# Gated delta-rule and softmax-attention branches, gated, merged and projected

A Trainium2 kernel in Tile, and a series of changes to it. Each change is traced through the code, then its result is given.

The kernel normalises 256 tokens, projects them with `proj_t` and `proj_n`, and splits fp32 operands into `hi` and `lo` halves so that TensorE can accumulate the partial products in PSUM. The list `ORDER` fixes the projection blocks, and `tick()`, called between groups of matmuls, advances generators in `Queue` objects that emit the smaller stages: scores, `inverse`, `solve`, `attend` and the weight sums. A yielded wait of 0.5 lasts one tick, so the waits place each stage in the code order. SBUF tiles of pool `big` mostly share tags with one slot each, and a new tile of a tag gets the slot when every access to the former one is done. Data dependencies are tracked per access and become semaphores, except between two matmuls or PE transposes, while instructions without `pin` may be reordered.

## The inputs

The reference program's inputs, by name, type and shape:

~~~text
x: float32 [1, 256, 2048]
pre_norm_w: float32 [1, 2048]
w_in: float32 [1, 2048, 12304]
conv_w: float32 [1, 4, 3072]
a_log: float32 [1, 8]
dt_bias: float32 [1, 8]
gdn_norm_w: float32 [1, 128]
w_branch_a: float32 [1, 1024, 2048]
w_branch_b: float32 [1, 1024, 2048]
w_out: float32 [1, 2048, 2048]
post_norm_w: float32 [1, 2048]
~~~

## The kernel

This version passes the check below. Parts that the changes do not touch are left out, as marked.

~~~python
from contextlib import ExitStack
import concourse.bass as bass
import concourse.tile as tile
from concourse import mybir
from concourse.masks import make_identity
from concourse._compat import with_exitstack
F32 = mybir.dt.float32
F32R = mybir.dt.float32r
BF16 = mybir.dt.bfloat16
AF = mybir.ActivationFunctionType
ALU = mybir.AluOpType
AX = mybir.AxisListType
P = 128
EPS = 1e-6
NEG = -1e30
WARM = 2
WARM2 = 1
STATS = 1, 2, 4, 5
PG_WAIT = 3.5
PGT_WAIT = 1
D_WAIT = 6.5
SC_WAIT = 4
T_WAIT = (5, 4, 4, 4)
M_WAIT = 2
W_WAIT = 5
L_WAIT = 6
LC_WAIT = 5.5
INV = (0.56, 2)
SLOW = 8
V_WAIT1 = 3
V_WAIT2 = 6
SV_WAIT = 1
OS_WAIT = 3
A_WAIT1 = 1.5
A_WAIT2 = 1.5
A_WAIT3 = 5
A_WAIT4 = 1
G_WAIT = (4, 5)
ORDER = (
    "q0 mv0 zg0 q1 kq2 kq3 zg1 v0 v1 v2 ga0 zm0 zm1 mv1 v3 mk0 mk1 mk2 mk3 ga1 ga2 ua0 ua1"
).split()
class Halves:
    def __init__(self, *halves):
        self.halves = halves
    def __getitem__(self, i):
        p, k, *rest = i
        n = self.halves[0].shape[1]
        first = k.start if isinstance(k, slice) else k
        o = first // n * n
        k = slice(k.start - o, k.stop - o) if isinstance(k, slice) else k - o
        return self.halves[first // n][(p, k, *rest)]
class Queue:
    def __init__(self):
        self.items = []
        self.wait = 0.0
    def add(self, gen):
        self.items.append(gen)
    def tick(self):
        self.wait -= 0.5
        while self.items and self.wait <= 1e-6:
            try:
                self.wait += next(self.items[0])
            except StopIteration:
                self.items.pop(0)
        if not self.items:
            self.wait = 0.0
    def drain(self):
        while self.items:
            self.tick()
@with_exitstack
# ... lines 71 to 85 left out
):
    nc = tc.nc
    B, S, D = x.shape
    NT = S // P
    KT = D // P
    H = a_log.shape[1]
    HD = gdn_norm_w.shape[1]
    GW = H * HD
    NTAP = conv_w.shape[1]
    assert B == 1 and NT == 2 and HD == P and H == 8
    xf = x.rearrange("b s d -> (b s) d")
    of = out.rearrange("b s d -> (b s) d")
# ... lines 98 to 101 left out
    CQ, CK, CV, CZ = 0, GW, 2 * GW, 3 * GW
    CMQ = 4 * GW + 2 * H
    CMK, CMV, CMZ = CMQ + GW, CMQ + 2 * GW, CMQ + 3 * GW
    CGA = CMQ + 4 * GW
    CGB = CGA + D
    cst = ctx.enter_context(tc.tile_pool(name="cst", bufs=1))
    big = ctx.enter_context(tc.tile_pool(name="big", bufs=1))
    wraw = ctx.enter_context(tc.tile_pool(name="wraw", bufs=3))
    wspl = ctx.enter_context(tc.tile_pool(name="wspl", bufs=3))
    wk = ctx.enter_context(tc.tile_pool(name="wk", bufs=2))
    dram = ctx.enter_context(tc.tile_pool(name="dram", bufs=1, space=bass.MemoryType.DRAM))
    early = ExitStack()
    wf = early.enter_context(tc.tile_pool(name="wf", bufs=8))
    acc = ctx.enter_context(tc.tile_pool(name="acc", bufs=4, space=bass.MemoryType.PSUM))
    aux = ctx.enter_context(tc.tile_pool(name="aux", bufs=4, space=bass.MemoryType.PSUM))
    def acc_tile(name):
        return acc.tile([P, 512], F32, tag="acc", name=name)
    def aux_tile(name):
        return aux.tile([P, 512], F32, tag="aux", name=name)
    gq, vq, mq = Queue(), Queue(), Queue()
    aq, bq = Queue(), Queue()
    after = [0]
    extra = []
    held = []
    def tick():
        after[0] -= 0.5
        for q in (gq, vq, mq, *(() if held else (aq, bq)), *extra):
            q.tick()
    pin = tc.keep_in_program_order
    def mm(*args, **kwargs):
        return pin(nc.tensor.matmul(*args, **kwargs))
    def tr(*args):
        return pin(nc.tensor.transpose(*args))
    NCV = 3 * GW // P
    nba = 2 * H
    ZG = (0, 348, 696, GW + nba)
    ZW, ZBA = ZG[3] - ZG[2], GW - ZG[2]
    nrow = cst.tile([KT, P], F32, name="nrow")
    rawk = [big.tile([P, KT // 2, 512], F32, tag=f"g{i}", name=f"rawf_k{i}") for i in range(2)]
    ones = cst.tile([P, P], F32, name="ones")
    nc.vector.memset(ones, 1.0)
    warm = aux_tile("warm")
    for i in range(WARM):
        mm(warm[:, :P], ones, ones, start=True, stop=True)
    pfirst = [acc_tile(f"a_k0_{m}") for m in range(4)]
    zeros = rawk[1][:, KT // 2 - 1]
    nc.vector.memset(zeros, 0.0)
    mm(pfirst[0], ones, zeros, start=True, stop=False)
    nc.scalar.dma_start(rawk[0][:, 0, :P], w_in[:P, CK : CK + P])
    nc.scalar.dma_start(nrow, pre_norm_w.rearrange("o (k p) -> (o k) p", p=P))
    prow = big.tile([P, P], F32, tag="ga", name="prow")
    xall = big.tile([P, NT, D], F32, tag="u1", name="x")
    xs = [xall[:, t, :] for t in range(NT)]
    for c in range(KT // 2):
        for t in range(NT):
            cs = slice(c * 256, (c + 1) * 256)
            nc.sync.dma_start(xs[t][:, cs], xf[t * P : (t + 1) * P, cs])
        for k in range(2 * c, 2 * c + 2):
            c0 = 0 if k else P
            nc.sync.dma_start(rawk[k // 8][:, k % 8, c0:], w_in[k * P : (k + 1) * P, CK + c0 : CK + 512])
    ident = cst.tile([P, P], F32, name="ident")
    make_identity(nc, ident)
    rstd = cst.tile([P, NT], F32, name="rstd")
    epst = cst.tile([P, 1], F32, name="epst")
# ... lines 166 to 170 left out
    adrow = cst.tile([1, nba], F32, name="adrow")
    nc.sync.dma_start(adrow[:, :H], a_log)
    nc.sync.dma_start(adrow[:, H:], dt_bias)
    mask_t = cst.tile([P, P], F32, name="mask_t")
# ... lines 175 to 178 left out
    tri_u = cst.tile([P, P], F32, name="tri_u")
# ... lines 180 to 183 left out
    mask_m = cst.tile([P, 2 * P], F32, name="mask_m")
# ... lines 185 to 194 left out
    xps = [cst.tile([P, NTAP - 1 + S], F32, name=f"xp_{i}") for i in range(3)]
# ... lines 196 to 199 left out
    def split(raw, shape, name):
        splits[0] += 1
        pool = fourth[0] if fourth and splits[0] % 4 == 0 else wspl
        hi = pool.tile(shape, F32R, tag="hi", name=f"hi_{name}")
        lo = pool.tile(shape, F32R, tag="lo", name=f"lo_{name}")
        nc.scalar.copy(hi, raw)
        nc.vector.tensor_tensor(lo, raw, hi.bitcast(F32), op=ALU.subtract)
        return hi, lo
    ncol = cst.tile([P, KT], F32, name="ncol")
    hT = Halves(*(big.tile([P, KT // 2, 2 * S], F32R, tag=f"hT{i}", name=f"hT_{i}") for i in range(2)))
    ssx = cst.tile([P, NT, 4], F32, name="ssx")
# ... lines 211 to 218 left out
    def turned(c, pt):
        hi = wspl.tile([P, 2, 512], F32R, tag="hi", name=f"hi_k0_{c}")
        lo = wspl.tile([P, 2, 512], F32R, tag="lo", name=f"lo_k0_{c}")
        for i in range(2):
            k = 2 * c + i
            pr, raw = pt[i], rawk[k // 8][:, k % 8]
            begin = 0 if k else P
            if k == 0:
                pin(nc.scalar.copy(hi[:, i, :P], raw[:, :P]))
                pin(nc.vector.tensor_tensor(lo[:, i, :P], raw[:, :P], hi[:, i, :P].bitcast(F32), op=ALU.subtract))
            pin(nc.scalar.activation(hT[:, k, :S], pr, AF.Copy, scale=ncol[:, k : k + 1]))
            pin(nc.scalar.copy(hi[:, i, begin:], raw[:, begin:]))
            pin(
                nc.vector.scalar_tensor_tensor(
                    hT[:, k, S:], pr, ncol[:, k : k + 1], hT[:, k, :S].bitcast(F32), op0=ALU.mult, op1=ALU.subtract
                )
            )
            pin(
                nc.vector.tensor_tensor(
                    lo[:, i, begin:], raw[:, begin:], hi[:, i, begin:].bitcast(F32), op=ALU.subtract
                )
            )
            parts.append((hi[:, i], lo[:, i]))
    def stats(c):
        cs = slice(c * 512, (c + 1) * 512)
        for t in range(NT):
            j0 = wk.tile([P, 512], BF16, tag="jy", name=f"jx_{c}_{t}")
# ... lines 246 to 253 left out
    nrstd = cst.tile([P, NT], F32, name="nrstd")
    qscale = cst.tile([P, NT], F32, name="qscale")
    dgs = [wf.tile([P, P], F32, tag="f256", name=f"dg_{t}") for t in range(NT)]
    def root():
        pin(nc.scalar.activation(rstd, rstd, AF.Sqrt, bias=epst, scale=1.0 / D))
    def factors():
        pin(nc.vector.reciprocal(rstd, rstd))
        pin(nc.vector.tensor_scalar_mul(nrstd, rstd, -1.0))
        pin(nc.vector.tensor_scalar_mul(qscale, rstd, float(HD) ** -0.5))
        for t in range(NT):
            pin(nc.vector.tensor_scalar_mul(dgs[t], ident, rstd[:, t : t + 1]))
# ... lines 265 to 300 left out
    rrow = cst.tile([P, S], F32, name="rrow")
# ... lines 302 to 305 left out
    pcol = cst.tile([P, P], F32, name="pcol")
# ... lines 307 to 310 left out
    nad = cst.tile([P, nba], F32, name="nad")
    nc.vector.tensor_copy(nad, pcp[:, P : P + nba])
    na, dtb = nad[:, :H], nad[:, H:]
    def proj_t(col, name):
        pts = [acc_tile(f"a_{name}_{m}") for m in range(2)]
        for kb in range(2):
            raw = wraw.tile([P, 8, 256], F32, tag="raw", name=f"raw_{name}_{kb}")
            nc.sync.dma_start(
                raw, w_in[kb * 1024 : (kb + 1) * 1024, col : col + 256].rearrange("(k p) c -> p k c", p=P)
            )
            for m in range(2):
                hi, lo = split(raw[:, :, m * P : (m + 1) * P], [P, 8, P], f"{name}_{kb}_{m}")
                for k0 in range(0, 8, 2):
                    ks = range(k0, k0 + 2)
                    for kk in ks:
                        k = kb * 8 + kk
                        mm(pts[m], hi[:, kk, :], hT[:, k, :], start=(k == 0), stop=False)
                    for kk in ks:
                        k = kb * 8 + kk
                        mm(pts[m][:, :S], lo[:, kk, :], hT[:, k, :S], start=False, stop=(k == KT - 1))
                    if k0 % 4 == 2:
                        tick()
        return pts
    def proj_n(w, col, stat, nk, name, width=512, bank=acc_tile):
        pts = [bank(f"a_{name}_{t}")[:, :width] for t in range(NT)]
        for kb in range(nk // 4):
            raw = wraw.tile([P, 4, width], F32, tag="raw", name=f"raw_{name}_{kb}")
            nc.sync.dma_start(raw, w[kb * 512 : (kb + 1) * 512, col : col + width].rearrange("(k p) c -> p k c", p=P))
            for u in range(2):
                hi, lo = split(raw[:, 2 * u : 2 * u + 2, :], [P, 2, width], f"{name}_{kb}_{u}")
                for kk in range(2):
                    k = kb * 4 + u * 2 + kk
                    for t in range(NT):
                        sh = stat[:, k, t * P : (t + 1) * P]
                        sl = stat[:, k, S + t * P : S + (t + 1) * P]
                        mm(pts[t], sh, hi[:, kk, :], start=(k == 0), stop=False)
                        mm(pts[t], sh, lo[:, kk, :], start=False, stop=False)
                        mm(pts[t], sl, hi[:, kk, :], start=False, stop=(k == nk - 1))
                    tick()
        return pts
    beta = cst.tile([P, NT, H], F32, name="beta")
    gcol = cst.tile([P, NT, H], F32, name="gcol")
    gx = cst.tile([P, H], F32, name="gx")
    dec = big.tile([P, H, 3 * P], F32, tag="u1", name="dec")
# ... lines 355 to 357 left out
    def decays():
        pbt = [pt[:, ZBA:ZW] for pt in pzg]
        zz = cst.tile([P, NT, H], F32, name="zz")
        sp = cst.tile([P, NT, H], F32, name="sp")
# ... lines 362 to 391 left out
        grs = cst.tile([nba, P], F32, name="grs")
        nc.vector.tensor_copy(grs, pgt[0:nba, :P])
        g_d = dram.tile([nba, P], F32, name="g_d")
        nc.gpsimd.dma_start(g_d, grs)
        grow = big.tile([P, NT, H, P], F32, tag="z0", name="grow")
# ... lines 397 to 421 left out
        one = wk.tile([P, 2], F32, tag="mx", name="one")
        pin(nc.vector.memset(one, 1.0))
        identity.append(big.tile([P, 16, 64], F32, tag="tv", name="tv"))
# ... lines 425 to 440 left out
    def halves(pt, name):
        y = wf.tile([P, S], F32, tag="f256", name=f"y_{name}")
        nc.scalar.copy(y, pt[:, S:])
        nc.vector.tensor_tensor(y, pt[:, :S], y, op=ALU.add)
        return y
    def conv_silu(y, m, late=None):
        xp = xps[xpi[0] % 3]
        xpi[0] += 1
# ... lines 449 to 458 left out
    HG = H // 2
    gsl, gvt = [], []
    for g in range(2):
        gt = big.tile([P, HG * 6 * P + NT * HG * P], F32, tag=f"g{g}", name=f"gdn_{g}")
        gsl.append(gt[:, : HG * 6 * P].rearrange("p (h n) -> p h n", h=HG))
        gvt.append(gt[:, HG * 6 * P :].rearrange("p (t h e) -> p t h e", t=NT, h=HG))
    def sl(h):
        return gsl[h // HG][:, h % HG, :]
    def vt(t, h):
        return gvt[h // HG][:, t, h % HG, :]
    nrm = cst.tile([P, 2, NT, H], F32, name="nrm")
    ssk, ssq = nrm[:, 0], nrm[:, 1]
    cj = cst.tile([P, NT, H], F32, name="cj")
    sk = cst.tile([P, NT, H], F32, name="sk")
    ssoo = cst.tile([P, NT, H], F32, name="ssoo")
    fo = cst.tile([P, NT, H], F32, name="fo")
    l_d = dram.tile([4, H, 64, 64], F32, name="l_d")
    t_d = dram.tile([4, H, 64, 64], F32, name="t_d")
    sc_left = [H]
    def score_pair(h, kT, qT):
        kqs = []
        for m in range(2):
            kq = big.tile([P, 2, 2 * S], F32R, tag=("tt", "tw")[m], name=f"kq_{h + m}")
# ... lines 482 to 491 left out
        for m in range(2):
            for t in range(NT):
                i = 2 * m + t
                jq = wk.tile([P, P], BF16, tag="jq", name=f"jq_{h + m}_{t}")
# ... lines 496 to 506 left out
    def scores(h, kq):
# ... lines 508 to 513 left out
        jk = wk.tile([P, P], BF16, tag="jk", name=f"jk_{h}")
# ... lines 515 to 544 left out
    def lazily(make):
        made = []
        def get():
            if not made:
                made.append(make())
            return made[0]
        return get
    def zm_tile():
        assert not decaying
        return big.tile([P, H // 2, NT, 2 * P], F32, tag="z0", name="zm")
    z_tiles = {
        "zg": lazily(lambda: big.tile([P, NT, GW], F32, tag="z2", name="zg")),
# ... lines 557 to 559 left out
    def gate_columns(n, t, c0, c1):
        if n == "zm":
            return zm()[:, c0 // S : c1 // S, t, :]
        return zg()[:, t, c0:c1]
    def silu_out(n, c0, c1, pts):
        for t in range(NT):
            pin(
                nc.scalar.activation(
                    gate_columns(n, t, c0, c1), pts[t][:, : c1 - c0], AF.Silu, scale=rstd[:, t : t + 1]
                )
            )
    def silu_gate(n, c):
        c0, c1 = (ZG[c], ZG[c + 1]) if n == "zg" else (c * 512, (c + 1) * 512)
        silu_out(n, c0, c1, proj_n(w_in, {"zg": CZ, "zm": CMZ}[n] + c0, hT, KT, f"{n}{c}", c1 - c0))
    kTs = [[] for _ in range(H // 2)]
    def keys(p):
        pk = proj_t(CK + 2 * p * P, f"k{2 * p}")
        kTs[p] += [halves(pk[m], f"k{2 * p + m}") for m in range(2)]
        for m in range(2):
            conv_silu(kTs[p][m], H + 2 * p + m)
    def queries(p):
        h = 2 * p
        pq = proj_t(CQ + h * P, f"q{h}")
        qTs = [halves(pq[m], f"q{h + m}") for m in range(2)]
        for m in range(2):
            conv_silu(qTs[m], h + m)
        gq.add(score_pair(h, kTs[p], qTs))
        if p == H // 2 - 1:
            gq.add(inverse())
            gq.add(solve())
    inv = []
    def inverse():
        lc = big.tile([P, 64, 64], F32, tag="u1", name="lc")
        (tv,) = identity
        tw = big.tile([P, 16, 64], F32, tag="tw", name="tw")
        rows = [slice(16 * r, 16 * r + 16) for r in range(4)]
        yield 0.5
        for js in rows:
            nc.gpsimd.dma_start(lc[0:32, js], l_d.rearrange("b h j i -> (b h) j i")[:, js])
        def copy(r, g):
            pin(nc.scalar.copy(lc[32 * g : 32 * g + 32, rows[r]], lc[0:32, rows[r]]))
        yield LC_WAIT
        for g in range(1, 4):
            copy(0, g)
        for j in range(63):
            if j < 48 and j % 16 in (4, 7, 10):
                copy(j // 16 + 1, (j % 16 - 1) // 3)
            n, r = j // 4 + 1, 63 - j
            pin(
                nc.vector.tensor_tensor(
                    tw[:, :n, :r],
                    lc[:, j : j + 1, j + 1 :].to_broadcast([P, n, r]),
                    tv[:, :n, j : j + 1].to_broadcast([P, n, r]),
                    op=ALU.mult,
                )
            )
            pin(nc.vector.tensor_tensor(tv[:, :n, j + 1 :], tv[:, :n, j + 1 :], tw[:, :n, :r], op=ALU.subtract))
            yield INV[after[0] > 0]
        for g in range(4):
            pin(
                nc.gpsimd.dma_start(
                    t_d.rearrange("b h (c g) i -> g (b h) c i", g=4)[g], tv[32 * g : 32 * g + 32]
                )
            )
        while vq.items or v_left[0]:
            yield 0.5
        for t, tag in enumerate(("tt", "tw")):
            tl = big.tile([P, H, P], F32, tag=tag, name=f"inv_{t}")
            inv.append(tl)
            nc.gpsimd.memset(tl[64:P, :, 0:64], 0.0)
            for p_ in range(2):
                ps = slice(p_ * 64, p_ * 64 + 64)
                pin(nc.gpsimd.dma_start(tl[ps, :, ps], t_d[2 * t + p_].rearrange("h c i -> c h i")))
        yield L_WAIT
        lo_, hi_ = slice(0, 64), slice(64, 128)
        tmp = big.tile([P, NT, H, 64], F32, tag="tv", name="tmp")
        def blocks(name):
            pts = [aux_tile(f"{name}_{t}") for t in range(NT)]
            return [pt.rearrange("p (h c) -> p h c", h=H) for pt in pts]
        pb = blocks("tl")
        for t in range(NT):
            for h in range(H):
                tr(pb[t][lo_, h, :], inv[t][lo_, h, 0:64], ident[lo_, lo_])
            nc.scalar.copy(tmp[lo_, t], pb[t][lo_])
        yield SV_WAIT
        pb = blocks("ltl")
        for t in range(NT):
            for h in range(H):
                mm(pb[t][hi_, h, :], sl(h)[lo_, t * 4 * P + 64 : t * 4 * P + 128], tmp[lo_, t, h], start=True, stop=True)
            nc.scalar.copy(tmp[hi_, t], pb[t][hi_])
        yield SV_WAIT
        pb = blocks("tlt")
        for t in range(NT):
            for h in range(H):
                mm(pb[t][lo_, h, :], tmp[hi_, t, h], inv[t][hi_, h, 64:128], start=True, stop=True)
            nc.vector.tensor_scalar_mul(inv[t][lo_, :, 64:128], pb[t][lo_], -1.0)
        yield SV_WAIT
    def moved(blocks, back, name, writer=nc.gpsimd):
        n = blocks.shape[1] // 4
        d = dram.tile([4, P, n], F32, name=f"{name}_d")
        pin(writer.dma_start(d.rearrange("i (r j) x -> (i r) (j x)", j=4), blocks))
        pin(nc.gpsimd.dma_start(back.rearrange("p (i x) -> p i x", i=4), d.rearrange("i k x -> k i x")))
    def v_tok(h, vTs):
        yield V_WAIT1
        tl = big.tile([P, 2, 4 * P], F32, tag="tt", name=f"vx_{h}")
        blocks = tl[:, 0].rearrange("p (j m t c) -> p m t j c", j=4, m=2, t=NT)
        for m in range(2):
            nc.vector.transpose(blocks[:, m], vTs[m].rearrange("p (t r j) -> p t j r", t=NT, j=4))
        moved(tl[:, 0], tl[:, 1], f"vx_{h}")
        yield V_WAIT2
        while sc_left[0]:
            yield 1
        back = tl[:, 1].rearrange("p (i m t c) -> p t m i c", i=4, m=2, t=NT)
        for t in range(NT):
            pin(
                nc.vector.tensor_tensor(
                    gvt[h // HG][:, t, h % HG : h % HG + 2, :].rearrange("p m (i c) -> p m i c", i=4),
                    back[:, t],
                    sk[:, t, h : h + 2].unsqueeze(2).unsqueeze(3).to_broadcast([P, 2, 4, 32]),
                    op=ALU.mult,
                )
            )
    v_left = [H // 2]
    def values(p):
        h = 2 * p
        pv_ = proj_t(CV + h * P, f"v{h}")
        vTs = [halves(pv_[m], f"v{h + m}") for m in range(2)]
        for m in range(2):
            conv_silu(vTs[m], 2 * H + h + m)
        vq.add(v_tok(h, vTs))
        v_left[0] -= 1
        after[0] = SLOW
    ga_ = big.tile([P, D // 512, NT, 512], F32, tag="ga", name="ga")
    spare = ga_[:, D // 512 - 1].rearrange("p t n -> p (t n)")
    def ga(c, t):
        return ga_[:, c, t, :]
    def free_tile(shape, dtype, tag, name):
        gq.drain()
        return big.tile(shape, dtype, tag=tag, name=name)
    gb_tile = lazily(lambda: free_tile([P, D // 512, NT, 512], F32, "g1", "gb"))
    obs = []
    def ob_tile():
        while not obs:
            gq.tick()
        return obs[0]
    def gate_place(n, c, t):
        return ga(c, t) if n == "ga" else gb_tile()[:, c, t, :]
    def sigmoid_gate(n, col, c):
        pts = proj_n(w_in, col + c * 512, hT, KT, f"{n}{c}")
        for t in range(NT):
            nc.scalar.activation(gate_place(n, c, t), pts[t], AF.Sigmoid, scale=rstd[:, t : t + 1])
    oaT = [None]
    oas, tqs = [], []
    formed = []
    sq = Queue()
    extra.append(sq)
    def block(w, c, h, x):
        return w[h * 512 : (h + 1) * 512, (c + x) * 512 : (c + x + 1) * 512].rearrange("(k p) c -> p k c", p=P)
    def fetch(tq, w, c, order):
        for i in order:
            nc.gpsimd.dma_start(tq[i], block(w, c, *((0, 0), (1, 1), (0, 1))[i]))
    def weight_sums(tq, w, c, wait):
        yield wait
        for o, a in ((0, 2), (1, 0)):
            for u in range(2):
                us = slice(2 * u, 2 * u + 2)
                pin(nc.vector.tensor_tensor(tq[o][:, us], tq[o][:, us], tq[a][:, us], op=ALU.add))
                yield 1
            if o == 0:
                nc.gpsimd.dma_start(tq[2], block(w, c, 1, 1), accum_op=ALU.add)
        formed.append(True)
    def prepare(tq, w, c, order):
        fetch(tq, w, c, order)
        formed.clear()
        sq.add(weight_sums(tq, w, c, T_WAIT[len(tqs)]))
        tqs.append(tq)
    def product(a, raw, banks, first, name):
        for u in range(2):
            hi, lo = split(raw[:, 2 * u : 2 * u + 2, :], [P, 2, 512], f"{name}_{u}")
            for kk in range(2):
                k = 2 * u + kk
                for (ah, al), pt, new in zip(a, banks, first):
                    mm(pt, ah[:, k], hi[:, kk, :], start=(new and k == 0), stop=False, skip_group_check=True)
                    mm(pt, ah[:, k], lo[:, kk, :], start=False, stop=False, skip_group_check=True)
                    mm(pt, al[:, k], hi[:, kk, :], start=False, stop=(k == 3), skip_group_check=True)
                tick()
    def quarters(x):
        def quarter(t, h):
            ks = slice(4 * h, 4 * h + 4)
            return x[:, ks, t * P : (t + 1) * P], x[:, ks, S + t * P : S + (t + 1) * P]
        return quarter
    def load(w, h, c, name):
        raw = wraw.tile([P, 4, 512], F32, tag="raw", name=f"raw_{name}{c}_{h}")
        nc.sync.dma_start(raw, w[h * 512 : (h + 1) * 512, c * 512 : (c + 1) * 512].rearrange("(k p) c -> p k c", p=P))
        return raw
    def seven(quarter, s_, tq, w, c, banks, name, fill=lambda i: None, done=lambda b: None):
        c11, c12, c21, c22 = banks
        s5 = tq[0][:, 0]
# ... lines 758 to 781 left out
    def steps(*fs):
        for f in fs:
            yield 0.5
            f()
    def later(f):
        yield 1
        f()
    def branch_pair(i):
        c = 2 * i
        while not oas:
            sq.tick()
            gq.tick()
        if i:
            bq.drain()
        if not fourth:
            aq.drain()
            early.close()
            fourth.append(ctx.enter_context(tc.tile_pool(name="wx", bufs=1)))
        c11, c12, c21, c22 = (acc_tile(f"a_ua{c}_{n}") for n in ("11", "12", "21", "22"))
        place = {id(c11): (c, 0), id(c12): (c + 1, 0), id(c21): (c, 1), id(c22): (c + 1, 1)}
        def done(b):
            cc, t = place[id(b)]
            nc.vector.tensor_tensor(ga(cc, t), ga(cc, t), b, op=ALU.mult)
        gate = gate_beside(*(("ga", 3, CGA), ("gb", 0, CGB))[i])
        def beside(j):
            if j == 3:
                if i == 0:
                    z = [z_tile(k, "ua2") for k in range(3)]
                    prepare(z, wa, 2, (0, 1, 2))
                else:
                    gb23 = gb_tile()[:, 2:4].rearrange("p c t n -> p (c t) n")
                    prepare((gb23, z_tile(0, "ub"), z_tile(2, "ub")), wb, 0, (0, 2, 1))
            gate(j)
        seven(quarters(oaT[0]), oas, tqs[-1], wa, c, (c11, c12, c21, c22), f"ua{c}", fill=beside, done=done)
        if i == 1:
            iq.add(input_sums())
    def gate_beside(n, g, col):
        quarter = quarters(hT)
        pts = [aux_tile(f"a_{n}{g}_{t}") for t in range(NT)]
        def gate(h):
            raw = load(w_in[:, col : col + D], h, g, n)
            product([quarter(0, h), quarter(1, h)], raw, pts, [h == 0] * 2, f"{n}{g}_{h}")
            if h == 3:
                for t in range(NT):
                    nc.scalar.activation(gate_place(n, g, t), pts[t], AF.Sigmoid, scale=rstd[:, t : t + 1])
        return gate
    def z_tile(i, name):
        return big.tile([P, 4, 512], F32, tag=f"z{i}", name=f"tq_{name}_{i}")
# ... lines 830 to 832 left out
    def sum_tiles(name):
        tls = [big.tile([P, 2, 4, P], F32R, tag=tg, name=f"{name}_{tg}") for tg in ("tt", "tw", "tv")]
        last = [wk.tile([P, 4, P], F32R, tag="s", name=f"{name}4_{p}") for p in ("hi", "lo")]
        return [tl[:, 0] for tl in tls] + last[:1], [tl[:, 1] for tl in tls] + last[1:]
    def input_sums():
        hi, lo = sum_tiles("obs")
        l = big.tile([P, 4, 4, P], F32, tag="z1", name="obs_f")
        l = [l[:, i] for i in range(4)]
        quarter = quarters(obs[0])
        def whole(o, t, h):
            a, b = (x.bitcast(F32) for x in quarter(t, h))
            nc.vector.tensor_tensor(l[o], a, b, op=ALU.add)
        def less(o, a, b):
            nc.vector.tensor_tensor(l[o], l[a], l[b], op=ALU.subtract)
        def part(i):
            nc.scalar.copy(hi[i], l[i])
            nc.vector.tensor_tensor(lo[i], l[i], hi[i].bitcast(F32), op=ALU.subtract)
# ... lines 850 to 869 left out
    def solve():
        oT = big.tile([P, H, 2 * S], F32R, tag="u1", name="oaT")
# ... lines 872 to 885 left out
        def normed(t, oz):
            pso = [aux_tile(f"so_{t}_{g}") for g in range(2)]
            for g, ps in enumerate(pso):
                for hh in range(4):
                    h = g * 4 + hh
                    o_ = slice(hh * P, (hh + 1) * P)
                    if t == 0:
                        mm(ps[:, o_], sl(h)[:, 2 * P : 3 * P], vt(0, h), start=True, stop=True)
                    else:
                        mm(ps[:, o_], sl(h)[:, 3 * P : 4 * P], vt(0, h), start=True, stop=False)
                        mm(ps[:, o_], sl(h)[:, 5 * P : 6 * P], vt(1, h), start=False, stop=True)
            for g, ps in enumerate(pso):
                for hh in range(4):
                    h = g * 4 + hh
                    jq = wk.tile([P, P], BF16, tag="jq", name=f"jo_{t}_{h}")
                    nc.scalar.activation(
                        jq, ps[:, hh * P : (hh + 1) * P], AF.Square, accum_out=ssoo[:, t, h : h + 1]
                    )
                yield 0.5
            nc.vector.tensor_scalar(
                fo[:, t, :], ssq[:, t, :], EPS, EPS * P, op0=ALU.add, op1=ALU.mult
            )
            nc.vector.scalar_tensor_tensor(
                fo[:, t, :], ssoo[:, t, :], 1.0 / P, fo[:, t, :], op0=ALU.mult, op1=ALU.add
            )
            nc.scalar.activation(fo[:, t, :], fo[:, t, :], AF.Sqrt)
            nc.vector.reciprocal(fo[:, t, :], fo[:, t, :])
            for g in range(2):
                for hh in range(4):
                    h = g * 4 + hh
                    nc.vector.scalar_tensor_tensor(
                        oz[:, g, hh, :],
                        pso[g][:, hh * P : (hh + 1) * P],
                        fo[:, t, h : h + 1],
                        zg()[:, t, h * P : (h + 1) * P],
                        op0=ALU.mult,
                        op1=ALU.mult,
                    )
                yield 0.5
        gn = pcol[:, NTAP * NCV : NTAP * NCV + 1]
        def halved(hi, lo, p3):
            nc.scalar.activation(hi, p3, AF.Copy, scale=gn)
            nc.vector.scalar_tensor_tensor(lo, p3, gn, hi.bitcast(F32), op0=ALU.mult, op1=ALU.subtract)
        def turned_outputs(ozs):
            a = {}
            for t in (1, 0):
                for g in range(2):
                    pt = aux_tile(f"ot_{t}_{g}")
                    for hh in range(4):
                        tr(pt[:, hh * P : (hh + 1) * P], ozs[t][:, g, hh, :], ident)
                    a[t, g] = pt.rearrange("p (h n) -> p h n", n=P)
            for t in (1, 0):
                for g in range(2):
                    ks = slice(4 * g, 4 * g + 4)
                    halved(oT[:, ks, t * P : (t + 1) * P], oT[:, ks, S + t * P : S + (t + 1) * P], a[t, g])
                yield 1
            oa_f = big.tile([P, 2, 4, P], F32, tag="tv", name="oa_f")
            x, y = (oa_f[:, i] for i in range(2))
            nc.scalar.copy(x, a[1, 1])
            nc.vector.tensor_tensor(a[1, 1], a[1, 0], x, op=ALU.subtract)
            nc.scalar.copy(y, a[0, 0])
            nc.vector.tensor_tensor(a[0, 0], a[1, 1], y, op=ALU.subtract)
            nc.scalar.copy(x, a[0, 0])
            yield 1
            nc.vector.tensor_tensor(a[0, 1], a[0, 1], x, op=ALU.add)
            nc.vector.tensor_tensor(a[1, 0], y, a[1, 0], op=ALU.subtract)
            yield 1
            sums = [None] * 4
            for i, o, tag in ((0, (1, 1), "tt"), (1, (0, 0), "tw"), (3, (0, 1), None), (2, (1, 0), "tv")):
                if tag:
                    tl = big.tile([P, 2, 4, P], F32R, tag=tag, name=f"oas_{i}")
                    sums[i] = tl[:, 0], tl[:, 1]
                else:
                    sums[i] = [wk.tile([P, 4, P], F32R, tag="s", name=f"oas_{i}_{n}") for n in ("hi", "lo")]
                halved(*sums[i], a[o])
                yield 1
            oas.extend(sums)
        while vq.items or v_left[0]:
            yield 1
        for t, which in ((0, 0), (0, 1), (1, 0)):
            step(t, which)
            yield SV_WAIT
        ozs = [big.tile([P, 2, HG, P], F32, tag=tg, name=f"oz_{t}") for t, tg in enumerate(("tv", "tw"))]
        for t in range(NT):
            yield from normed(t, ozs[t])
        obs.append(big.tile([P, H, 2 * S], F32R, tag="g0", name="obT"))
        tg = big.tile([P, 2, 4, 512], F32, tag="g1", name="tq_g")
        tz = big.tile([P, 4, 512], F32, tag="z2", name="tq_z")
        tq = tg[:, 0], tg[:, 1], tz
        prepare(tq, wa, 0, (0, 2, 1))
        yield OS_WAIT
        while attended[0] < H:
            yield 0.5
        held.append(True)
        yield from turned_outputs(ozs)
        held.pop()
    mv = big.tile([P, NT, GW], F32, tag="z1", name="mv")
    def attention_values(c):
        pts = proj_n(w_in, CMV + c * 512, hT, KT, f"mv{c}")
        for t in range(NT):
            nc.scalar.activation(mv[:, t, c * 512 : (c + 1) * 512], pts[t], AF.Copy, scale=rstd[:, t : t + 1])
    attended = [0]
    def attend(h, qTs, kTs):
        yield A_WAIT1
        ss, mxs, sms = [], [], []
        for m in range(2):
            qT, kT = qTs[m], kTs[m]
            ps = aux_tile(f"ms_{h + m}")
            mm(ps[:, 0:P], qT[:, :P], kT[:, :P], start=True, stop=True)
            mm(ps[:, P : 3 * P], qT[:, P:], kT, start=True, stop=True)
            s = wk.tile([P, 3 * P], F32, tag="s", name=f"s_{h + m}")
            mx = wk.tile([P, 2], F32, tag="mx", name=f"mx_{h + m}")
            sm = wk.tile([P, 2], F32, tag="sm", name=f"sm_{h + m}")
            nc.vector.scalar_tensor_tensor(
                s[:, 0:P], ps[:, 0:P], qscale[:, 0:1], mask_m[:, P:], op0=ALU.mult, op1=ALU.add
            )
            nc.vector.scalar_tensor_tensor(
                s[:, P:], ps[:, P : 3 * P], qscale[:, 1:2], mask_m, op0=ALU.mult, op1=ALU.add
            )
            nc.vector.tensor_reduce(mx[:, 0:1], s[:, 0:P], axis=AX.X, op=ALU.max, negate=True)
            nc.vector.tensor_reduce(mx[:, 1:2], s[:, P:], axis=AX.X, op=ALU.max, negate=True)
            nc.scalar.activation(s[:, 0:P], s[:, 0:P], AF.Exp, bias=mx[:, 0:1], accum_out=sm[:, 0:1])
            nc.scalar.activation(s[:, P:], s[:, P:], AF.Exp, bias=mx[:, 1:2], accum_out=sm[:, 1:2])
            nc.vector.reciprocal(sm, sm)
            ss.append(s)
            sms.append(sm)
        yield A_WAIT2
        for s, sm in zip(ss, sms):
            nc.scalar.activation(s[:, 0:P], s[:, 0:P], AF.Copy, scale=sm[:, 0:1])
            nc.scalar.activation(s[:, P:], s[:, P:], AF.Copy, scale=sm[:, 1:2])
        yield 0.5
        blocks = spare[:, : 6 * P]
        to = blocks.rearrange("p (i m b r) -> p m b i r", i=4, m=2, b=3)
        for m in range(2):
            pin(nc.vector.transpose(to[:, m], ss[m].rearrange("p (b c i) -> p b i c", b=3, i=4)))
        back = wk.tile([P, 6 * P], F32, tag="pT", bufs=1, name=f"pT_{h}")
        moved(blocks, back, f"pT_{h}", nc.scalar)
        pT = back.rearrange("p (j m b r) -> p m b j r", j=4, m=2, b=3)
        attended[0] += 2
        yield A_WAIT3
        gate = zm()[:, h // 2].rearrange("p t x -> p (t x)").rearrange("p (j m t r) -> p m t j r", j=4, m=2, t=NT)
        for m in range(2):
            po = aux_tile(f"po_{h + m}")
            hc = slice((h + m) * P, (h + m + 1) * P)
            mm(po[:, :S], mv[:, 0, hc], pT[:, m, 0:2], start=True, stop=False)
            mm(po[:, P:S], mv[:, 1, hc], pT[:, m, 2], start=False, stop=True)
            nc.vector.tensor_tensor(
                gate[:, m], po[:, :S].rearrange("p (t j r) -> p t j r", t=NT, j=4), gate[:, m], op=ALU.mult
            )
        bq.add(split_attention(h, gate))
    def split_attention(h, om):
        yield A_WAIT4
        while not obs:
            yield 0.5
        obT = obs[0]
        for m in range(2):
            hi, lo = (obT[:, h + m, c0 : c0 + S].rearrange("p (t j r) -> p t j r", t=NT, j=4) for c0 in (0, S))
            nc.scalar.copy(hi, om[:, m])
            nc.vector.tensor_tensor(lo, om[:, m], hi.bitcast(F32), op=ALU.subtract)
        yield 0.5
    zq = Queue()
    extra.append(zq)
    def turned_gate(p):
        yield G_WAIT[p > 0]
        blocks = ga_[:, 2, p % 2]
        to = blocks.rearrange("p (i m t r) -> p t m i r", i=4, m=2, t=NT)
        x = zm()[:, p]
        for t in range(NT):
            pin(nc.vector.transpose(to[:, t], x[:, t].rearrange("p (m c i) -> p m i c", m=2, i=4)))
        moved(blocks, x.rearrange("p t x -> p (t x)"), f"zm_{p}")
    def attention(p):
        h = 2 * p
        pq = proj_t(CMQ + h * P, f"mq{h}")
        qTs = [halves(pq[m], f"mq{h + m}") for m in range(2)]
        pk = proj_t(CMK + h * P, f"mk{h}")
        kTs = [halves(pk[m], f"mk{h + m}") for m in range(2)]
        for m in range(2):
            nc.vector.tensor_tensor(kTs[m], kTs[m], rrow, op=ALU.mult)
        aq.add(attend(h, qTs, kTs))
    merged = []
    wq = Queue()
    extra.append(wq)
    def weighted(c, pb, wait=1):
        yield wait
# ... lines 1070 to 1076 left out
    def branch(c):
        wq.add(weighted(c, proj_n(wb, c * 512, ob_tile(), H, f"ub{c}"), W_WAIT))
    for m in range(4):
        kTs[m // 2].append(halves(pfirst[m], f"k{m}"))
    pzg = proj_n(w_in, CZ + ZG[2], hT, KT, "zg2", ZW, aux_tile)
    late.append(lambda: silu_out("zg", ZG[2], GW, pzg))
    gq.add(decays())
    for m in range(4):
        conv_silu(kTs[m // 2][m % 2], H + m, late)
    for blk in ORDER:
        n, c = blk[:2].rstrip("0123456789"), int(blk[-1])
        if n in ("q", "kq"):
            if n == "kq":
                keys(c)
            queries(c)
        elif n in ("zg", "zm"):
            silu_gate(n, c)
        elif n == "v":
            values(c)
        elif n == "mv":
            attention_values(c)
        elif n == "mk":
            zq.add(turned_gate(c))
            attention(c)
        elif n == "ua":
            branch_pair(c)
        else:
            sigmoid_gate(n, {"ga": CGA, "gb": CGB}[n], c)
    gq.drain()
    def ready(cond):
        while not cond():
            for q in (dq, sq, iq, wq, mq):
                q.tick()
    sigmoid_gate("gb", CGB, 1)
# ... lines 1111 to 1123 left out
    mT = [big.tile([P, KT // 2, 2 * S], F32R, tag="u1", name="mT_0")]
    SH, SL = sum_tiles("sum")
    def freed(i):
        return gb_tile()[:, i // 2, i % 2, :]
    sf = [freed(i).rearrange("p (k n) -> p k n", n=P) for i in range(4)]
    y_sums, turned_blocks = [], []
    def merge(c):
        while c not in merged:
            yield 0.5
        yield M_WAIT
# ... lines 1134 to 1166 left out
    root = wk.tile([P, 1], F32, tag="rstd", name="root")
# ... lines 1168 to 1170 left out
    mT.append(big.tile([P, KT // 2, 2 * S], F32R, tag="hT0", name="mT_1"))
# ... lines 1172 to 1175 left out
    def beside_first(i):
        if i < 2:
            product([ob(0, i), ob(1, i)], load(wb, i, 3, "ub"), pb, [i == 0] * 2, f"ub3_{i}")
        if i == 1:
            wq.add(weighted(3, pb))
            mq.add(merge(3))
            spare = big.tile([P, 2, 4, 512], F32, tag="hT1", name="tq_y2")
# ... lines 1183 to 1187 left out
    postw = big.tile([P, D], F32, tag="z2", name="postw")
    nc.gpsimd.dma_start(postw, post_norm_w.broadcast_to([P, D]))
    yw = [big.tile([P, D], F32, tag=f"z{1 - t}", name=f"yw_{t}") for t in range(NT)]
    ssy_ = cst.tile([P, NT, 4], F32, name="ssy")
    ssy = [ssy_[:, t] for t in range(NT)]
    def weigh(c, t, pt, i=None, c0=0, width=512):
        jy = wk.tile([P, 512], BF16, tag="jy", name=f"jy_{c}_{t}_{c0}")[:, :width]
        cs = slice(c * 512 + c0, c * 512 + c0 + width)
        i = c if i is None else i
        pin(nc.scalar.activation(jy, pt, AF.Square, accum_out=ssy[t][:, i : i + 1]))
        pin(nc.vector.tensor_tensor(yw[t][:, cs], pt, postw[:, cs], op=ALU.mult))
    def so_far(t, first=None):
        rb = wk.tile([P, 2], F32, tag="mx", name=f"rb_{t}_{first is None}")[:, 0:1]
# ... lines 1201 to 1206 left out
    def finish(t, rb):
        rs = wk.tile([P, 1], F32, tag="rstd", name=f"rs_{t}")
# ... lines 1209 to 1222 left out
    def rest(c, h, pts):
        product([second_half(t, h) for t in range(NT)], load(wo, 2 + h, c, "y"), pts, [False, False], f"y{c}_{h}")
    parts = []
    def last_parts(kb):
        raw = load(wo, kb, 3, "y")
        tl = big.tile([P, 2, 2, 2, 512], F32R, tag=("g0", "hT1")[kb - 2], name=f"keep_{kb}")
# ... lines 1229 to 1250 left out
    hx = big.tile([P, NT, D], F32, tag="u1", name="hx")
# ... lines 1252 to 1261 left out
    def last(t, pt, c0, width):
        for k in range(8):
            hi, lo = (x[:, k % 2, c0 : c0 + width] for x in parts[k // 2])
            sh, sl_ = (x[:, k % 4] for x in second_half(t, k // 4))
            mm(pt, sh, hi, start=False, stop=False, skip_group_check=True)
            mm(pt, sh, lo, start=False, stop=False, skip_group_check=True)
            mm(pt, sl_, hi, start=False, stop=(k == 7), skip_group_check=True)
# ... lines 1269 to 1279 left out
_INS = ["x", "pre_norm_w", "w_in", "conv_w", "a_log", "dt_bias", "gdn_norm_w", "w_branch_a", "w_branch_b", "w_out", "post_norm_w"]
_OUTS = [((1, 256, 2048), "float32")]
def kernel(**inputs):
# ... lines 1283 to 1289 left out
    for name in _INS:
        a = _np.ascontiguousarray(inputs[name])
        arrays[f"in_{name}_dram"] = a
        args.append(nc.dram_tensor(f"in_{name}_dram", a.shape, _mybir.dt.from_np(a.dtype), kind="ExternalInput").ap())
    for i, (shape, dtype) in enumerate(_OUTS):
        dt = _mybir.dt.from_np(_np.dtype(dtype))
        args.append(nc.dram_tensor(f"out_{i}_dram", shape, dt, kind="ExternalOutput").ap())
# ... lines 1297 to 1302 left out
~~~

## The check

Each version is built for the chip and then run in the instruction-level simulator with its race detector on. The run must end, and the outputs must be finite and agree with the reference within bounds. A version can fail by a data race (a PSUM bank conflict among them), a semaphore race, a deadlock, NaN or inf, wrong values, a read of memory that it has not written, or a refusal by the build. The simulator fills memory that was never written with NaN and refuses most reads of bytes that still belong to an earlier tile. Tile gives a tile its slot at its first write; tiles of one tag take their slots in the order in which the code first writes them, while other ready work may be reordered; a deadlock over slots is found when the kernel is built.

## Change 1, to the kernel above

~~~diff
--- before.py
+++ after.py
@@ -35,7 +35,7 @@
 A_WAIT2 = 1.5
 A_WAIT3 = 5
 A_WAIT4 = 1
-G_WAIT = (4, 5)
+G_WAIT = (4, 5, 5, 7)
 ORDER = (
     "q0 mv0 zg0 q1 kq2 kq3 zg1 v0 v1 v2 ga0 zm0 zm1 mv1 v3 mk0 mk1 mk2 mk3 ga1 ga2 ua0 ua1"
 ).split()
@@ -122,10 +122,9 @@
     aq, bq = Queue(), Queue()
     after = [0]
     extra = []
-    held = []
     def tick():
         after[0] -= 0.5
-        for q in (gq, vq, mq, *(() if held else (aq, bq)), *extra):
+        for q in (gq, vq, mq, aq, bq, *extra):
             q.tick()
     pin = tc.keep_in_program_order
     def mm(*args, **kwargs):
@@ -717,7 +716,9 @@
         return w[h * 512 : (h + 1) * 512, (c + x) * 512 : (c + x + 1) * 512].rearrange("(k p) c -> p k c", p=P)
     def fetch(tq, w, c, order):
         for i in order:
-            nc.gpsimd.dma_start(tq[i], block(w, c, *((0, 0), (1, 1), (0, 1))[i]))
+            sent = nc.gpsimd.dma_start(tq[i], block(w, c, *((0, 0), (1, 1), (0, 1))[i]))
+            if not oas:
+                pin(sent)
     def weight_sums(tq, w, c, wait):
         yield wait
         for o, a in ((0, 2), (1, 0)):
@@ -924,34 +925,39 @@
                 yield 0.5
         gn = pcol[:, NTAP * NCV : NTAP * NCV + 1]
         def halved(hi, lo, p3):
-            nc.scalar.activation(hi, p3, AF.Copy, scale=gn)
-            nc.vector.scalar_tensor_tensor(lo, p3, gn, hi.bitcast(F32), op0=ALU.mult, op1=ALU.subtract)
-        def turned_outputs(ozs):
+            hi, lo = (x.rearrange("p h (i y) -> p h i y", i=4) for x in (hi, lo))
+            nc.scalar.copy(hi, p3)
+            nc.vector.tensor_tensor(lo, p3, hi.bitcast(F32), op=ALU.subtract)
+        backs = [ga_[:, 1 + t].rearrange("p t n -> p (t n)") for t in range(NT)]
+        def turned(t, oz):
+            blocks = big.tile([P, H * P], F32, tag=("tt", "tv")[t], name=f"ot_{t}")
+            to = blocks.rearrange("p (j h y) -> p j h y", j=4, h=H)
+            for g in range(2):
+                hs = slice(g * HG, (g + 1) * HG)
+                pin(nc.vector.transpose(to[:, :, hs], oz[:, g].rearrange("p h (r j) -> p j h r", j=4)))
+            moved(blocks, backs[t], f"ot_{t}", nc.scalar)
+        def turned_outputs():
             a = {}
-            for t in (1, 0):
+            for t in range(NT):
+                pin(nc.scalar.activation(backs[t], backs[t], AF.Copy, scale=gn))
+                whole_t = backs[t].rearrange("p (i h y) -> p h i y", i=4, h=H)
                 for g in range(2):
-                    pt = aux_tile(f"ot_{t}_{g}")
-                    for hh in range(4):
-                        tr(pt[:, hh * P : (hh + 1) * P], ozs[t][:, g, hh, :], ident)
-                    a[t, g] = pt.rearrange("p (h n) -> p h n", n=P)
-            for t in (1, 0):
+                    a[t, g] = whole_t[:, g * HG : (g + 1) * HG]
+            for t in range(NT):
                 for g in range(2):
                     ks = slice(4 * g, 4 * g + 4)
                     halved(oT[:, ks, t * P : (t + 1) * P], oT[:, ks, S + t * P : S + (t + 1) * P], a[t, g])
-                yield 1
-            oa_f = big.tile([P, 2, 4, P], F32, tag="tv", name="oa_f")
-            x, y = (oa_f[:, i] for i in range(2))
-            nc.scalar.copy(x, a[1, 1])
-            nc.vector.tensor_tensor(a[1, 1], a[1, 0], x, op=ALU.subtract)
-            nc.scalar.copy(y, a[0, 0])
-            nc.vector.tensor_tensor(a[0, 0], a[1, 1], y, op=ALU.subtract)
-            nc.scalar.copy(x, a[0, 0])
+                    yield 0.5
+            nc.vector.tensor_tensor(a[1, 1], a[1, 0], a[1, 1], op=ALU.subtract)
+            nc.vector.tensor_tensor(a[1, 0], a[0, 0], a[1, 0], op=ALU.subtract)
             yield 1
-            nc.vector.tensor_tensor(a[0, 1], a[0, 1], x, op=ALU.add)
-            nc.vector.tensor_tensor(a[1, 0], y, a[1, 0], op=ALU.subtract)
+            nc.vector.tensor_tensor(a[0, 0], a[1, 1], a[0, 0], op=ALU.subtract)
+            nc.vector.tensor_tensor(a[0, 1], a[0, 1], a[0, 0], op=ALU.add)
             yield 1
             sums = [None] * 4
-            for i, o, tag in ((0, (1, 1), "tt"), (1, (0, 0), "tw"), (3, (0, 1), None), (2, (1, 0), "tv")):
+            for i, o, tag in ((0, (1, 1), "tt"), (1, (0, 0), "tw"), (2, (1, 0), "tv"), (3, (0, 1), None)):
+                while not tag and attended[0] < H:
+                    yield 0.5
                 if tag:
                     tl = big.tile([P, 2, 4, P], F32R, tag=tag, name=f"oas_{i}")
                     sums[i] = tl[:, 0], tl[:, 1]
@@ -974,11 +980,7 @@
         tq = tg[:, 0], tg[:, 1], tz
         prepare(tq, wa, 0, (0, 2, 1))
         yield OS_WAIT
-        while attended[0] < H:
-            yield 0.5
-        held.append(True)
-        yield from turned_outputs(ozs)
-        held.pop()
+        yield from turned_outputs()
     mv = big.tile([P, NT, GW], F32, tag="z1", name="mv")
     def attention_values(c):
         pts = proj_n(w_in, CMV + c * 512, hT, KT, f"mv{c}")
@@ -1046,8 +1048,8 @@
     zq = Queue()
     extra.append(zq)
     def turned_gate(p):
-        yield G_WAIT[p > 0]
-        blocks = ga_[:, 2, p % 2]
+        yield G_WAIT[p]
+        blocks = ga_[:, 2, p % 2] if p < 3 else spare[:, : 4 * P]
         to = blocks.rearrange("p (i m t r) -> p t m i r", i=4, m=2, t=NT)
         x = zm()[:, p]
         for t in range(NT):
~~~

The change replaces the PSUM transposes of `turned_outputs` with reads of `backs` in `ga_`, defines `turned` to fill them, removes `held`, and pins the early `fetch` DMAs. Two things are to be checked: whether `backs` holds the turned `ozs` of both token tiles when `turned_outputs` reads it, and whether the pinned `fetch` DMAs get slots `g1` and `z2` without blocking the instructions that free them.

`backs[0]` is the whole of `ga_[:, 1]` and `backs[1]` the whole of `ga_[:, 2]`. Only `moved(blocks, backs[t], f"ot_{t}", nc.scalar)` in the new `turned` would fill them, yet the loop in `solve` still holds just `yield from normed(t, ozs[t])`: no line calls `turned(t, oz)`. Count ticks from the end of `v3`. `vq` empties at 18, which `inverse` sees at 19 because `gq` ticks before `vq`; then `L_WAIT` takes 12, the three `SV_WAIT` of `inverse` 6, the three steps 6, `normed` 8 and `OS_WAIT` 6, so `turned_outputs` starts at tick 57, inside `mk3`, or later by the ticks that the 63 steps of `inverse` run past 19. `turned_gate` has written both halves of `ga_[:, 2]` by tick 42. The first write to `ga_[:, 1]` is the sigmoid of `ga1`, after 64 + 16 = 80 ticks, which leaves room for a delay of more than twenty.

The pinned `fetch` DMAs need `g1` and `z2`. Their holders are read last in `normed`, by the `sl(h)` and `vt` matmuls and by `zg()`, all earlier in the code, so these slots come free.

The break is in the first place: `nc.scalar.activation(backs[t], backs[t], AF.Copy, scale=gn)` with `t` at 0 reads bytes of `ga_` that nothing has written.

Verdict: it reads memory that it has not written, or goes out of bounds.

Result: the version read memory that it had not written, or went out of bounds.

~~~text
RuntimeError: Attempt to read data for sbuf tensor ga_477 (id: 68) accessed memory that's uninitialized
~~~

## Change 2, to the kernel above

~~~diff
--- before.py
+++ after.py
@@ -23,19 +23,19 @@
 T_WAIT = (5, 4, 4, 4)
 M_WAIT = 2
 W_WAIT = 5
-L_WAIT = 6
+L_WAIT = 4.5
 LC_WAIT = 5.5
-INV = (0.56, 2)
+INV = (0.6, 2)
 SLOW = 8
 V_WAIT1 = 3
-V_WAIT2 = 6
+V_WAIT2 = 5
 SV_WAIT = 1
 OS_WAIT = 3
 A_WAIT1 = 1.5
 A_WAIT2 = 1.5
 A_WAIT3 = 5
 A_WAIT4 = 1
-G_WAIT = (4, 5)
+G_WAIT = 1.5
 ORDER = (
     "q0 mv0 zg0 q1 kq2 kq3 zg1 v0 v1 v2 ga0 zm0 zm1 mv1 v3 mk0 mk1 mk2 mk3 ga1 ga2 ua0 ua1"
 ).split()
@@ -616,10 +616,8 @@
             pin(nc.vector.tensor_tensor(tv[:, :n, j + 1 :], tv[:, :n, j + 1 :], tw[:, :n, :r], op=ALU.subtract))
             yield INV[after[0] > 0]
         for g in range(4):
-            pin(
-                nc.gpsimd.dma_start(
-                    t_d.rearrange("b h (c g) i -> g (b h) c i", g=4)[g], tv[32 * g : 32 * g + 32]
-                )
+            nc.gpsimd.dma_start(
+                t_d.rearrange("b h (c g) i -> g (b h) c i", g=4)[g], tv[32 * g : 32 * g + 32]
             )
         while vq.items or v_left[0]:
             yield 0.5
@@ -654,11 +652,11 @@
                 mm(pb[t][lo_, h, :], tmp[hi_, t, h], inv[t][hi_, h, 64:128], start=True, stop=True)
             nc.vector.tensor_scalar_mul(inv[t][lo_, :, 64:128], pb[t][lo_], -1.0)
         yield SV_WAIT
-    def moved(blocks, back, name, writer=nc.gpsimd):
+    def moved(blocks, back, name):
         n = blocks.shape[1] // 4
         d = dram.tile([4, P, n], F32, name=f"{name}_d")
-        pin(writer.dma_start(d.rearrange("i (r j) x -> (i r) (j x)", j=4), blocks))
-        pin(nc.gpsimd.dma_start(back.rearrange("p (i x) -> p i x", i=4), d.rearrange("i k x -> k i x")))
+        nc.gpsimd.dma_start(d.rearrange("i (r j) x -> (i r) (j x)", j=4), blocks)
+        nc.gpsimd.dma_start(back.rearrange("p (i x) -> p i x", i=4), d.rearrange("i k x -> k i x"))
     def v_tok(h, vTs):
         yield V_WAIT1
         tl = big.tile([P, 2, 4 * P], F32, tag="tt", name=f"vx_{h}")
@@ -671,13 +669,11 @@
             yield 1
         back = tl[:, 1].rearrange("p (i m t c) -> p t m i c", i=4, m=2, t=NT)
         for t in range(NT):
-            pin(
-                nc.vector.tensor_tensor(
-                    gvt[h // HG][:, t, h % HG : h % HG + 2, :].rearrange("p m (i c) -> p m i c", i=4),
-                    back[:, t],
-                    sk[:, t, h : h + 2].unsqueeze(2).unsqueeze(3).to_broadcast([P, 2, 4, 32]),
-                    op=ALU.mult,
-                )
+            nc.vector.tensor_tensor(
+                gvt[h // HG][:, t, h % HG : h % HG + 2, :].rearrange("p m (i c) -> p m i c", i=4),
+                back[:, t],
+                sk[:, t, h : h + 2].unsqueeze(2).unsqueeze(3).to_broadcast([P, 2, 4, 32]),
+                op=ALU.mult,
             )
     v_left = [H // 2]
     def values(p):
@@ -1017,9 +1013,9 @@
         blocks = spare[:, : 6 * P]
         to = blocks.rearrange("p (i m b r) -> p m b i r", i=4, m=2, b=3)
         for m in range(2):
-            pin(nc.vector.transpose(to[:, m], ss[m].rearrange("p (b c i) -> p b i c", b=3, i=4)))
+            nc.vector.transpose(to[:, m], ss[m].rearrange("p (b c i) -> p b i c", b=3, i=4))
         back = wk.tile([P, 6 * P], F32, tag="pT", bufs=1, name=f"pT_{h}")
-        moved(blocks, back, f"pT_{h}", nc.scalar)
+        moved(blocks, back, f"pT_{h}")
         pT = back.rearrange("p (j m b r) -> p m b j r", j=4, m=2, b=3)
         attended[0] += 2
         yield A_WAIT3
@@ -1043,16 +1039,15 @@
             nc.scalar.copy(hi, om[:, m])
             nc.vector.tensor_tensor(lo, om[:, m], hi.bitcast(F32), op=ALU.subtract)
         yield 0.5
-    zq = Queue()
-    extra.append(zq)
-    def turned_gate(p):
-        yield G_WAIT[p > 0]
-        blocks = ga_[:, 2, p % 2]
+    def turned_gate():
+        blocks = spare[:, : 4 * P]
         to = blocks.rearrange("p (i m t r) -> p t m i r", i=4, m=2, t=NT)
-        x = zm()[:, p]
-        for t in range(NT):
-            pin(nc.vector.transpose(to[:, t], x[:, t].rearrange("p (m c i) -> p m i c", m=2, i=4)))
-        moved(blocks, x.rearrange("p t x -> p (t x)"), f"zm_{p}")
+        for p in range(H // 2):
+            yield G_WAIT
+            x = zm()[:, p]
+            for t in range(NT):
+                nc.vector.transpose(to[:, t], x[:, t].rearrange("p (m c i) -> p m i c", m=2, i=4))
+            moved(blocks, x.rearrange("p t x -> p (t x)"), f"zm_{p}")
     def attention(p):
         h = 2 * p
         pq = proj_t(CMQ + h * P, f"mq{h}")
@@ -1096,7 +1091,8 @@
         elif n == "mv":
             attention_values(c)
         elif n == "mk":
-            zq.add(turned_gate(c))
+            if not c:
+                bq.add(turned_gate())
             attention(c)
         elif n == "ua":
             branch_pair(c)
~~~

The change retunes waits, unpins several DMAs and vector instructions, issues both `moved` DMAs from GpSimd, and makes `turned_gate` one generator on `bq` using `spare`. Two things are to be checked: whether each `zm` pair is turned through `spare` before `attend` multiplies into it, and whether the unpinned instructions of `moved` and `v_tok` leave an order in which every tile gets its slot.

`turned_gate()` enters `bq` before `attention(0)`, and `bq` is empty until then, since only `attend` adds to it. `held` is still empty, so every tick reaches `bq`. `G_WAIT` is 1.5, or three ticks, so pairs 0 to 3 are turned at ticks 3, 6, 9 and 12. The two `proj_t` calls of `attention(0)` give 16 ticks before `aq.add(attend(h, qTs, kTs))`, so all four pairs precede every multiply into `gate[:, m]`. `zm0` and `zm1` stand earlier in `ORDER`. The four uses of `spare[:, : 4 * P]` share bytes, and the tracked reads and writes order each transpose behind the DMA that reads the former block.

The slots concern `tt`, with one slot, and `pT` with `bufs=1`. `vq` and `aq` each run one generator at a time, so the multiplies of one `vx` tile precede the next `vx` transposes, and the `po` matmuls precede the next `pT` DMA. `inv_0` follows `while vq.items or v_left[0]`. The second DMA of `moved` depends on the first through `d`. Each holder's accesses thus stand before the next request, and an unpinned instruction that waits holds up none of them.

Verdict: it passes the check.

Result: the version passed the check.

## Change 3, on top of change 2

~~~diff
--- before.py
+++ after.py
@@ -627,7 +627,7 @@
             nc.gpsimd.memset(tl[64:P, :, 0:64], 0.0)
             for p_ in range(2):
                 ps = slice(p_ * 64, p_ * 64 + 64)
-                pin(nc.gpsimd.dma_start(tl[ps, :, ps], t_d[2 * t + p_].rearrange("h c i -> c h i")))
+                nc.gpsimd.dma_start(tl[ps, :, ps], t_d[2 * t + p_].rearrange("h c i -> c h i"))
         yield L_WAIT
         lo_, hi_ = slice(0, 64), slice(64, 128)
         tmp = big.tile([P, NT, H, 64], F32, tag="tv", name="tmp")
@@ -655,8 +655,8 @@
     def moved(blocks, back, name):
         n = blocks.shape[1] // 4
         d = dram.tile([4, P, n], F32, name=f"{name}_d")
-        nc.gpsimd.dma_start(d.rearrange("i (r j) x -> (i r) (j x)", j=4), blocks)
-        nc.gpsimd.dma_start(back.rearrange("p (i x) -> p i x", i=4), d.rearrange("i k x -> k i x"))
+        pin(nc.gpsimd.dma_start(d.rearrange("i (r j) x -> (i r) (j x)", j=4), blocks))
+        pin(nc.gpsimd.dma_start(back.rearrange("p (i x) -> p i x", i=4), d.rearrange("i k x -> k i x")))
     def v_tok(h, vTs):
         yield V_WAIT1
         tl = big.tile([P, 2, 4 * P], F32, tag="tt", name=f"vx_{h}")
~~~

The change unpins the DMAs that load the `inv` tiles from `t_d` and pins both DMAs of `moved` on the GpSimd queue. Two things are to be checked: whether every load of an `inv` tile follows the `t_d` writes whose bytes it reads, and whether the program order of the pinned `moved` DMAs is compatible with the order in which slots such as `tt` and `pT` become free.

`t_d` has shape `[4, H, 64, 64]`, and the view `"b h (c g) i -> g (b h) c i"` gives each of the four writes the rows with one value of `c` modulo 4, for all 32 pairs of block and head. A load reads `t_d[2 * t + p_]`, all 64 rows of one block, so each of the four loads overlaps all four writes. The writes stand earlier in `inverse`, so every load has four tracked read-after-write dependencies. The Trainium skill's page "DMA: Bandwidth & Descriptors" says that a shared queue does not order two DMAs and that the completion semaphore does; those dependencies supply that wait, so the pin was not what ordered them.

The pinned DMAs of `moved` come from `v_tok`, `turned_gate` and `attend`. A `vx` transpose waits for `tt`, released by multiplies behind the former tile's pinned return DMA. A `pT` return DMA waits for the one `pT` slot, released by `po` matmuls that `aq` emits before the next `attend` starts. The `zm` returns wait for their own transposes. Every such producer and release stands earlier in the code, so code order on the queue can always advance.

Verdict: it passes the check.

Result: the version passed the check.
